# A change to a kernel

A Trainium2 kernel in raw Bass. Each change is traced through the code before it is run; then its result is given, and at the end why.

## The inputs

From the reference program:

~~~python
D_MODEL = 1024
BATCH = 1
SEQ = 256
DEPTH = 2
HGRN_HEADS = 4
HGRN_HEAD_DIM = 128
HGRN_WIDTH = HGRN_HEADS * HGRN_HEAD_DIM
HGRN_CHUNK = 64
SB_HEADS = 8
SB_HEAD_DIM = 64
SB_WIDTH = SB_HEADS * SB_HEAD_DIM
SB_BLOCK = 128
FFN_DIM = 3584
N_EXPERTS = 8
TOP_K = 2
RMS_EPS = 1e-6
IN_WIDTH = 4 * HGRN_WIDTH + 3 * SB_WIDTH + 2 * D_MODEL
GRID_W = 64
CTX_LEN = 256
HEAD_DIM = 64
MIX_WIDTH = D_MODEL
GROUP_WIDTH = MIX_WIDTH // 2
N_Q_HEADS = GROUP_WIDTH // HEAD_DIM
N_KV_HEADS = N_Q_HEADS // 4
KV_WIDTH = N_KV_HEADS * HEAD_DIM
HYENA_WIDTH = GROUP_WIDTH
HYENA_ORDER = 2
HYENA_SHORT_CONV = 3
HYENA_EMB = 33
HYENA_HIDDEN = 64
HYENA_DECAY_TARGET = 1e-2
HYENA_SHORT_DECAY_PCT = 0.3
HYENA_LONG_DECAY_PCT = 1.5
Q_BLOCK = 128
WINDOW = 128
NA_ROWS = 8
NA_COLS = 16
ROPE_THETA = 10000.0
EPS = 1e-6
NEG_INF = -1e30
N_EVEN = (DEPTH + 1) // 2
N_ODD = DEPTH // 2
EVEN_SPLITS = (GROUP_WIDTH, KV_WIDTH, KV_WIDTH, (HYENA_ORDER + 1) * HYENA_WIDTH, GROUP_WIDTH, HYENA_WIDTH)
def setup_inputs(seed=0):
    out = dict(first_inputs(seed))
    for name, value in second_inputs(seed + 1).items():
        if name != "x":
            out[name + "_2"] = value
    return out
def setup_inputs(seed=0):
    import zlib
    import numpy as np
    out = dict(_drawn_inputs(seed))
    spreads = {}
    factors = {'hgrn_lb_logits': 2.962,
     'hgrn_out_norm': 2.982,
     'glob_q_norm_2': 8.0,
     'glob_k_norm_2': 8.0,
     'hy_conv_b_2': 2.693,
     'win_q_norm_2': 8.0,
     'win_k_norm_2': 8.0,
     'win_sink_2': 8.0,
     'nat_q_norm_2': 8.0,
     'nat_k_norm_2': 8.0,
     'nat_rpb_2': 38.292}
    for name, (base, spread) in spreads.items():
        noise = np.random.default_rng([zlib.crc32(name.encode()), seed]).standard_normal(out[name].shape)
        drawn = base * np.exp(spread * noise) if base else spread * noise
        out[name] = jnp.asarray(drawn.astype(out[name].dtype))
    for name, factor in factors.items():
        out[name] = (out[name] * factor).astype(out[name].dtype)
    return out
~~~

## The kernel

This version passes the check below. Parts that the changes do not touch are left out, as marked.

~~~python
from contextlib import ExitStack
import numpy as np
import concourse.bass as bass
from concourse import mybir
F32 = mybir.dt.float32
F32R = mybir.dt.float32r
BF16 = mybir.dt.bfloat16
I32 = mybir.dt.int32
ACT = mybir.ActivationFunctionType
ALU = mybir.AluOpType
AX = mybir.AxisListType
P = 128
D = 1024
KD = D // P
S = 256
F = 3584
E = 8
PW = 2048
# ... lines 19 to 25 left out
ADA = 12
OUTP = 4
FSTEP = F // 256
FFN = 3 * FSTEP
LAYER1 = IN1 + OUTP + OUTP
BLOCK1 = LAYER1 + FFN + LAYER1 + E * FFN
# ... lines 32 to 42 left out
S_MIX, S_FFN, S_FIN, S_NG, S_ON, S_LB, S_QK, S_CW, S_CB, S_SINK, S_ADA, S_ROUT, S_COND, S_HYP = np.cumsum(
# ... lines 44 to 92 left out
def two_blocks(nc, panels, x_in, ctx_in, consts_in, small_in, dft_in, decay_in, pos_in, w1_in, w2_in, w3_in,
               skip_in, rpb_in, out):
    stack = ExitStack()
    with stack:
        def sb(name, words, parts=P, dt=F32):
            return stack.enter_context(nc.sbuf_tensor(name, [parts, words], dt))
        sems = {}
        def sem(name):
            if name not in sems:
                sems[name] = stack.enter_context(nc.semaphore(name))
            return sems[name]
        seen = {}
        def nth(eng, name, k=1):
            key = (eng.engine, name)
            seen[key] = seen.get(key, 0) + k
            return seen[key]
# ... lines 109 to 113 left out
        hT = sb("hT", KD * 512)
        at_proj = nc.sbuf_base
        proj = sb("proj", 26 * 512)
        at_yT = nc.sbuf_base
        yT = sb("yT", KD * 512)
        at_arena = nc.sbuf_base
        arena = sb("arena", 9728)
# ... lines 121 to 127 stand in the diff
        stat = sb("stat", 16)
        rt = sb("rt", 400)
        zrow = sb("zrow", 640, dt=BF16)
        ps = stack.enter_context(nc.psum_tensor("ps", [P, 8, 512], F32))
        def over(name, at, first, words):
            return nc.alloc_sbuf_tensor_at(name, [P, words], F32R, offset=at + 4 * first)[:, :]
# ... lines 134 to 143 left out
        h_parts = over("h_parts", at_hT, 0, KD * 512).rearrange("p (k n) -> p k n", k=KD)
        y_parts = over("y_parts", at_yT, 0, KD * 512).rearrange("p (k n) -> p k n", k=KD)
        N_high = (over("N_high_even", at_arena, 6144, PW), over("N_high_odd", at_proj, 22 * 512, PW))
        def wide_high(p, a, b):
            at = (1, 3, 0)[p % 3] * PW
            return P_high[:, at + a:at + b]
# ... lines 150 to 152 left out
        h3 = hT[:, :].rearrange("p (k n) -> p k n", k=KD)
        y3 = yT[:, :].rearrange("p (k n) -> p k n", k=KD)
        x3 = xT[:, :].rearrange("p (k n) -> p k n", k=KD)
# ... lines 156 to 161 stand in the diff
            return ps[:, b:b + n, :].rearrange("p b n -> p (b n)")
        def slot(p, a, b):
            s = p % RING
            return ring[:, s * PW + a:s * PW + b]
# ... lines 166 to 170 left out
        def attention_units(layer):
            us = []
            def gqa(c, half, qt, stream, kind):
                r = slice(half * 64, half * 64 + 64)
                first = 0 if stream == 0 else 2
# ... lines 176 to 230 left out
        DONE = sem("panels_multiplied")
# ... lines 232 to 235 left out
        def _(sp):
# ... lines 237 to 239 left out
            sp.dma_start(xT[:, :], x_in).then_inc(sem("inputs_landed"), 16)
            sp.dma_start(sml[:, :], small_in).then_inc(sem("inputs_landed"), 16)
            sp.dma_start(cst[:, :], consts_in).then_inc(sem("inputs_landed"), 16)
            for s in range(RING):
                load(s, s)
            sp.dma_start(cT[:, :], ctx_in).then_inc(sem("context_landed"), 16)
            full = PANELS // RING
            with sp.Fori(1, full) as r:
                for s in range(RING):
                    sp.wait_ge(DONE, r * RING + (s - RING + 1))
# ... lines 250 to 254 left out
        def _(pe):
            at = [0]
            def mm(o, w, m, start, stop, skip=False):
                return nc.tensor.matmul(o, w, m, start=start, stop=stop, skip_group_check=skip)
            def landed(p, rounds=0):
                pe.wait_ge(LANDED[p % RING], 16 * (p // RING + 1) + rounds * 16)
            def take():
                p = at[0]
                at[0] += 1
                landed(p)
                return p
# ... lines 266 to 271 left out
            def norm(streams=1):
                pe.wait_ge(sem("squares_ready"), nth(pe, "squares_ready"))
                for s in range(streams):
                    for k in range(KD):
                        last = mm(bank(0)[:, s * S:(s + 1) * S], K(K_1024), h3[:, k, s * S:(s + 1) * S],
                                  k == 0, k == KD - 1)
                last.then_inc(sem("mean_square_ready"), 1)
# ... lines 279 to 289 left out
                pe.wait_ge(sem("wide_panel_split"), nth(pe, "wide_panel_split"))
# ... lines 291 to 507 left out
            def compact_expert(p0, e):
# ... lines 509 to 511 left out
                def up(p, b, count):
# ... lines 513 to 516 left out
                    last.then_inc(DONE, 1)
# ... lines 518 to 523 left out
                def down(p, f, count, hidden):
# ... lines 525 to 531 left out
                    last.then_inc(DONE, 1)
# ... lines 533 to 564 left out
            pe.wait_ge(sem("inputs_landed"), 48)
            for layer in range(2):
# ... lines 567 to 576 left out
                else:
                    router()
                    many = pe.value_load(crowded[0:1, 0:1], min_val=0, max_val=1)
                    with pe.If(many == 1):
                        with pe.Fori(0, E) as e:
                            ffn(at[0], e)
                    with pe.Else():
                        with pe.Fori(0, E) as e:
                            compact_expert(at[0], e)
# ... lines 586 to 613 stand in the diff
                        for cs in range(2):
                            for tb in range(2):
                                last = mm(bank(4 + 2 * m + cs),
# ... lines 617 to 641 stand in the diff
                def X(k, a, b):
                    return y_parts[:, k, a:b], h_parts[:, k, a:b]
# ... lines 644 to 650 left out
                def mean_square(i):
# ... lines 652 to 655 left out
                    mm(bank(4 + i % 2)[:, 0:n], K(K_BD), qk_square(i)[:, 0:n], True, True) \
                        .then_inc(sem("qk_mean_square"), 1)
                pe.wait_ge(sem("h_mod_split"), nth(pe, "h_mod_split", 2 * KD))
# ... lines 659 to 666 stand in the diff
                        pe.wait_ge(sem("pair_copied"), nth(pe, "pair_copied"))
# ... lines 668 to 686 left out
                    last.then_inc(DONE, 1)
# ... lines 688 to 696 left out
            def hyena():
                nat = yT[:, :]
                for j in range(8):
# ... lines 700 to 704 left out
                    for c in range(4):
# ... lines 706 to 711 stand in the diff
                        z = nat[:, s * 1024:(s + 1) * 1024]
                        if o == 1 and s == 0:
                            pe.wait_ge(sem("hyena_z_ready"), nth(pe, "hyena_z_ready"))
                        for m in range(2):
                            for cs in range(2):
                                for tb in range(2):
# ... lines 718 to 723 stand in the diff
                            if s:
# ... lines 725 to 730 left out
                        else:
                            if s:
                                pe.wait_ge(sem("hyena_y_done"), nth(pe, "hyena_y_done"))
                            for c in range(4):
                                for j in range(4):
                                    kc, cs = j // 2, j % 2
                                    last = mm(bank(4 + c // 2)[:, (c % 2) * S:(c % 2 + 1) * S],
# ... lines 738 to 743 stand in the diff
                n = len(us)
# ... lines 745 to 774 left out
                pe.wait_ge(sem("o_gated"), nth(pe, "o_gated", 2))
# ... lines 776 to 783 stand in the diff
                            last = mm(bank(2 * j + m)[:, 0:n], slot(q, k * 256 + m * P, k * 256 + (m + 1) * P),
                                      y3[:, k, 0:n], k == 0, k == KD - 1)
# ... lines 786 to 794 stand in the diff
                attend(layer)
                out2(layer)
        @block.scalar
        def _(act):
            chain = [0]
            def step(ins):
                chain[0] += 1
                ins.then_inc(sem("scalar_steps"), 1)
                act.wait_ge(sem("scalar_steps"), chain[0])
            def f(o, i, fn, **kw):
                return nc.scalar.activation(o, i, fn, **kw)
            panel = [0]
            def multiplied(k):
# ... lines 808 to 813 stand in the diff
                    act.wait_ge(sem("x_done"), nth(act, "x_done"))
                if streams == 2:
                    act.wait_ge(sem("context_landed"), 16)
                    step(f(h3[:, :, 0:S], x3, ACT.Square))
# ... lines 818 to 825 stand in the diff
            def wide_part(p):
                act.wait_ge(LANDED[p % RING], 16 * (p // RING + 1))
                if p > 2:
                    act.wait_ge(DONE, p - 2)
                f(wide_high(p, 0, PW), ring[:, (p % RING) * PW:(p % RING + 1) * PW], ACT.Copy) \
# ... lines 831 to 862 left out
            def hgrn(layer):
                q, kk = arena[:, 0:1024], arena[:, 1024:2048]
                e0 = arena[:, 3072:4096]
                E = [e0, arena[:, 4096:5120]]
# ... lines 867 to 876 left out
                f(e0, e0, ACT.Ln, bias=ones1).then_inc(sem("forget_log_ready"), 1)
                act.wait_ge(sem("key_exponent_ready"), nth(act, "key_exponent_ready"))
                f(kk, e0, ACT.Exp).then_inc(sem("hgrn_key_ready"), 1)
                if layer == 1:
                    act.wait_ge(sem("forget_abs_ready"), nth(act, "forget_abs_ready"))
                    step(f(e0, e0, ACT.Exp))
                    f(e0, e0, ACT.Ln, bias=ones1).then_inc(sem("forget_log_ready"), 1)
                for lv in range(8):
# ... lines 885 to 887 left out
                    f(v[:, :, 0, :], v[:, :, 0, :], ACT.Exp, scale=-1.0).then_inc(sem("level_decay_ready"), 1)
                act.wait_ge(sem("level_scores_ready"), nth(act, "level_scores_ready", 9))
                f(arena[:, 8192:8704], bank(4), ACT.Copy).then_inc(sem("cross_copied"), 1)
# ... lines 891 to 894 left out
                f(E[1][:, 512:1024], bank(7), ACT.Sqrt, bias=eps1).then_inc(sem("hgrn_root_ready"), 1)
                f(proj[:, GA * S:(GA + 16) * S], proj[:, GA * S:(GA + 16) * S], ACT.Sigmoid) \
                    .then_inc(sem("gates_ready"), 1)
            def stick():
                act.wait_ge(sem("hgrn_done"), nth(act, "hgrn_done"))
                f(y_parts[:, 0:4, S:512], y3[:, 0:4, 0:S], ACT.Copy).then_inc(sem("y_parts_high"), 1)
                for g in range(2):
# ... lines 902 to 906 left out
                    f(L, L, ACT.Ln, bias=ones1).then_inc(sem("stick_log_ready"), 1)
# ... lines 908 to 911 left out
                    f(y_parts[:, 4 + 2 * g:6 + 2 * g, S:512], bank(4 + g).rearrange("p (c n) -> p c n", c=2),
                      ACT.Copy).then_inc(sem("y_parts_high"), 1)
            def ffn(p0, e=0):
                sg = [arena[:, 0:512], arena[:, 512:1024]]
                def silu(p, f_, more):
                    act.wait_ge(DONE, more + (p + 1))
                    f(sg[f_ % 2], bank(f_ % 2), ACT.Silu).then_inc(sem("gate_silu_ready"), 1)
# ... lines 919 to 923 left out
            def high_part(p, before, rounds):
                act.wait_ge(LANDED[p % RING], rounds * 16 + 16 * (p // RING + 1))
                act.wait_ge(DONE, before + (p - 2))
                f(split(W_high, p, 0, PW), ring[:, (p % RING) * PW:(p % RING + 1) * PW], ACT.Copy) \
                    .then_inc(sem("panel_high"), 1)
            def silu_and_high(p0, e, before, n, src, made):
                sg = [arena[:, 0:n], arena[:, 512:512 + n]]
                eF, eR = e * FFN, e * (FFN // RING)
                def silu(p, f_, more):
                    act.wait_ge(DONE, more + (p + 1))
                    f(sg[f_ % 2], bank(f_ % 2)[:, 0:n], ACT.Silu).then_inc(sem("gate_activated"), 1)
                def hidden(f_, count):
                    act.wait_ge(sem(made), count)
                    a = (f_ % 2) * 512
                    f(hid_high[:, a:a + n], src(f_), ACT.Copy).then_inc(sem("hidden_high"), 1)
# ... lines 939 to 951 left out
            def dense_layer(p0):
                for k in range(KD):
                    act.wait_ge(sem("h_ready"), nth(act, "h_ready"))
                    f(h_high[:, k * S:(k + 1) * S], h3[:, k, 0:S], ACT.Copy).then_inc(sem("h_high_ready"), 1)
# ... lines 956 to 958 left out
            def compact_expert(p0, e):
                act.wait_ge(sem("tokens_gathered"), e + 1)
                f(xe_high[:, :], bank(2, 2), ACT.Copy).then_inc(sem("tokens_high"), 1)
                high_part(p0 + 1, e * FFN, e * (FFN // RING))
                silu_and_high(p0, e, e * FSTEP, 256, lambda f_: bank(6)[:, 0:S], "hidden_turned")
# ... lines 964 to 969 stand in the diff
                hgrn(layer)
                stick()
                mix_out()
                norm(between=None if layer else lambda: high_part(panel[0], 0, 0))
                if layer == 0:
                    dense_layer(panel[0])
                    panel[0] += FFN
                else:
                    act.wait_ge(sem("router_max_ready"), nth(act, "router_max_ready"))
                    for tb in range(2):
                        ins = f(rt[:, 16 + 8 * tb:24 + 8 * tb], rt[:, 8 * tb:8 * tb + 8], ACT.Exp,
                                bias=rt[:, 34 + tb:35 + tb])
# ... lines 982 to 985 left out
                    f(hN, bank(0, 4), ACT.Copy).then_inc(sem("h_tokens_copied"), 1)
                    act.wait_ge(sem("slot_weights_ready"), nth(act, "slot_weights_ready"))
                    f(G[:, S:], bank(4, 4), ACT.Copy).then_inc(sem("slot_weights_copied"), 1)
# ... lines 989 to 1004 left out
            act.dma_start(proj[:, 8192:9216], decay_in).then_inc(sem("filter_tables_landed"), 16)
# ... lines 1006 to 1013 stand in the diff
                    dst = proj[0:64, 2304:2560] if _ == 0 else proj[0:64, 2560:2816]
                    f(dst, src, ACT.Sin).then_inc(sem("filter_hidden_ready"), 1)
                for o in range(2):
# ... lines 1017 to 1039 stand in the diff
                    c, n = chunks[i][0:2]
                    f(qk_square(i)[:, 0:n], proj[:, c * 512:c * 512 + n], ACT.Square).then_inc(sem("qk_squared"), 1)
                def root(i):
                    if i >= 2:
                        act.wait_ge(sem("qk_normed"), qk_done[0] + i - 1)
                    act.wait_ge(sem("qk_mean_square"), nth(act, "qk_mean_square"))
                    n = chunks[i][1]
                    f(qk_root(i)[:, 0:n], bank(4 + i % 2)[:, 0:n], ACT.Sqrt, bias=eps1).then_inc(sem("qk_root_ready"), 1)
                for p in range(IN2):
                    multiplied(1)
                    if p + 2 < IN2:
                        narrow_part(p0, p + 2)
                    b = 2 * (p % 2)
                    wide = layer == 0 or p in (2, 5, 6, 7, 8)
                    o = proj[:, 2 * p * 512:(2 * p + 2) * 512]
                    i = bank(b, 2)
                    if not wide:
                        o = o.rearrange("q (a n) -> q a n", a=2)[:, :, 0:S]
                        i = i.rearrange("q (a n) -> q a n", a=2)[:, :, 0:S]
                    f(o, i, ACT.Silu if p >= 9 else ACT.Copy).then_inc(sem("pair_copied"), 1)
                    for c in range(len(chunks)):
                        if squares[c] == p:
                            root(c)
                    if any(squares[c] == p + 1 for c in range(len(chunks))):
                        act.wait_ge(sem("pair_copied"), IN2 * layer + p + 1)
                    for c in range(len(chunks)):
                        if squares[c] == p + 1:
                            square(c)
                qk_done[0] += len(chunks)
            def hyena():
                nat = yT[:, :]
                for j in range(8):
                    act.wait_ge(sem("natural_ready"), nth(act, "natural_ready"))
                    f(nat[:, j * 512:(j + 1) * 512], bank(j % 2), ACT.Copy).then_inc(sem("natural_copied"), 1)
            def attend(layer):
                us = attention_units(layer)
                n = len(us)
                def turned_copy(j):
# ... lines 1078 to 1081 left out
                    f(probsT(j)[:, 0:kk], bank(2 + j % 2)[:, 0:kk], ACT.Copy).then_inc(sem("probsT_ready"), 1)
# ... lines 1083 to 1109 left out
                        turned_copy(i - 2)
# ... lines 1111 to 1120 stand in the diff
                            src = bass.AP(rpb_in.tensor, h * 465 + (7 - r) * 31 + 15 - 63, [[1, 64], [31, 4], [1, 64]])
# ... lines 1122 to 1134 stand in the diff
            act.dma_start(out, xT[:, :]).then_inc(sem("out_stored"), 16)
            act.wait_ge(sem("out_stored"), 16)
        @block.gpsimd
        def _(pool):
            pool.memset(zrow[:, :], 0.0).then_inc(sem("accumulators_free"), 1)
            for layer in range(2):
                k = arena[:, 1024:2048]
                for lv in range(8):
# ... lines 1143 to 1147 left out
                    E = arena[:, 3072 + (lv % 2) * 1024:][:, 0:1024]
# ... lines 1149 to 1162 left out
        def _(dve):
            chain = [0]
            def step(ins):
                chain[0] += 1
                ins.then_inc(sem("vector_steps"), 1)
                dve.wait_ge(sem("vector_steps"), chain[0])
            V = nc.vector
            panel = [0]
            def multiplied(k):
                panel[0] += k
                dve.wait_ge(DONE, panel[0])
            def signal(ins, name):
                ins.then_inc(sem(name), 1)
                made[name] = made.get(name, 0) + 1
                dve.wait_ge(sem(name), made[name])
            made = {}
            def announce(name):
                dve.sem_inc(sem(name), 1)
                made[name] = made.get(name, 0) + 1
            def norm(col, out3=None, name="h_ready", between=None):
                if between:
                    between()
                dve.wait_ge(sem("root_ready"), nth(dve, "root_ready"))
                step(V.reciprocal(rstd[:, 0:S], rstd[:, 0:S]))
                for k in range(KD):
                    o = h3[:, k, 0:S] if out3 is None else out3[:, k, :]
                    ins = V.scalar_tensor_tensor(o, x3[:, k, :], sml[:, col + k:col + k + 1], rstd[:, 0:S],
                                                 ALU.mult, ALU.mult)
                    if out3 is None:
                        signal(ins, name)
                    elif k < KD - 1:
                        step(ins)
                    else:
                        signal(ins, name)
            def wide_part(p):
                dve.wait_ge(sem("wide_panel_high"), nth(dve, "wide_panel_high"))
                V.tensor_tensor(wide_low(p, 0, PW), ring[:, (p % RING) * PW:(p % RING + 1) * PW],
                                wide_high(p, 0, PW).bitcast(F32), ALU.subtract).then_inc(sem("wide_panel_split"), 1)
# ... lines 1201 to 1219 left out
            def hgrn(layer):
                q, kk, b = arena[:, 0:1024], arena[:, 1024:2048], arena[:, 2048:3072]
                e0, lf = arena[:, 3072:4096], arena[:, 4096:5120]
                E = [e0, lf]
# ... lines 1224 to 1286 left out
                for j in range(2):
# ... lines 1288 to 1292 left out
                    ins = V.tensor_tensor(y3[:, 2 * j:2 * j + 2, 0:S], t.rearrange("p (a n) -> p a n", a=2),
# ... lines 1294 to 1326 left out
            def mix_out():
# ... lines 1328 to 1345 left out
                for j in range(OUTP):
                    multiplied(1)
                    o = xT[:, j * 512:(j + 1) * 512]
                    ins = V.tensor_tensor(o, o, bank(j), ALU.add)
# ... lines 1350 to 1407 left out
            dve.wait_ge(sem("inputs_landed"), 48)
            for layer in range(2):
# ... lines 1410 to 1415 left out
                if layer == 0:
                    dense_layer(panel[0])
                    panel[0] += FFN
                    for j in range(4):
                        o = xT[:, j * 512:(j + 1) * 512]
                        ins = V.tensor_tensor(o, o, bank(4 + j), ALU.add)
# ... lines 1422 to 1456 left out
            for tb in range(2):
                ins = V.tensor_tensor(dg[:, :, tb, :], K(K_ID).unsqueeze(1).to_broadcast([P, 8, P]),
# ... lines 1459 to 1484 left out
            def compact_expert(p0, e):
                first = e * FFN + FFN
# ... lines 1487 to 1493 left out
            def add_rows(count):
                for j in range(4):
                    dve.wait_ge(sem("rows_spread"), count + (j + 1))
                    o = xT[:, j * 512:(j + 1) * 512]
                    V.tensor_tensor(o, o, bank(6 + j % 2), ALU.add).then_inc(sem("rows_added"), 1)
                dve.wait_ge(sem("rows_added"), count + 4)
            def dense_expert(e):
# ... lines 1501 to 1508 left out
                V.tensor_tensor(xT[:, :], xT[:, :], arena[:, 6144:8192], ALU.add).then_inc(sem("expert_added"), 1)
# ... lines 1510 to 1521 left out
            announce("combine_free")
            announce("x_done")
            norm(S_FIN, out3=x3, name="x_done")
            def hyena_filters():
                dve.wait_ge(sem("filter_tables_landed"), nth(dve, "filter_tables_landed", 16 * 7))
                arg = proj[0:64, 2944:3200]
# ... lines 1528 to 1534 stand in the diff
                    step(V.tensor_scalar(turn, turn, 12582912.0, None, ALU.subtract))
                    for part in (6.28125, 0.0019350051879882812, 3.019916050561733e-07):
                        step(V.scalar_tensor_tensor(arg, turn, -part, arg, ALU.mult, ALU.add))
                    signal(V.tensor_scalar(arg, arg, 3.1415925, -3.1415925, ALU.min, ALU.max), "filter_phase_ready")
                for o in range(2):
                    dve.wait_ge(sem("filter_taps_sum"), nth(dve, "filter_taps_sum"))
# ... lines 1541 to 1552 stand in the diff
                            t = arena[:, ((o * 2 + m) * 2 + cs) * 512:][:, 0:512]
                            step(V.tensor_tensor(t, bank(4 + 2 * m + cs), rn, ALU.mult))
# ... lines 1555 to 1589 stand in the diff
                    if p + 2 < IN2:
                        narrow_part(p0, p + 2)
# ... lines 1592 to 1605 left out
            def short_conv(j):
                hu = proj[:, (C_HU + j) * 512:(C_HU + j + 1) * 512]
                t = arena[:, 8192 + (j % 2) * 512:8704 + (j % 2) * 512]
                src, dst = (a.rearrange("p (s t) -> p s t", s=2) for a in (hu, t))
# ... lines 1610 to 1616 left out
            def narrow_part(p0, p):
                q = p0 + p
                dve.wait_ge(sem("wide_panel_high"), nth(dve, "wide_panel_high"))
                V.tensor_tensor(wide_low(q, 0, PW), ring[:, (q % RING) * PW:(q % RING + 1) * PW],
                                N_high[p % 2].bitcast(F32), ALU.subtract).then_inc(sem("wide_panel_split"), 1)
# ... lines 1622 to 1668 left out
            def attend(layer):
# ... lines 1670 to 1676 left out
                for i in range(n + 4):
# ... lines 1678 to 1697 left out
                    if 1 <= i <= n:
# ... lines 1699 to 1702 left out
                        step(V.reciprocal(rs, stat[:, 8 + j % 4:9 + j % 4]))
                        signal(V.tensor_scalar(pr, pr, rs, None, ALU.mult), "probs_ready")
                    if i >= 4:
                        u = us[i - 4]
                        dve.wait_ge(sem("o_ready"), nth(dve, "o_ready"))
                        o = bank(4 + (i - 4) % 2)[u["half"] * 64:u["half"] * 64 + 64, 0:P]
# ... lines 1709 to 1714 stand in the diff
                        for s, dst in enumerate((x3, c3)[:2 - layer]):
# ... lines 1716 to 1730 stand in the diff
    n = w.shape[1] // 256
    return w.reshape(KD, P, n, 256).transpose(2, 1, 0, 3).reshape(n, P, PW)
# ... lines 1733 to 1738 left out
def kernel(**inputs):
# ... lines 1740 to 1743 left out
    at = 0
    def put(block):
        nonlocal at
        panels[at:at + len(block)] = block
        at += len(block)
# ... lines 1749 to 1757 left out
    for layer in range(2):
# ... lines 1759 to 1763 left out
        for j in range(2):
            put(A[j:j + 1])
            put(B[j:j + 1])
        put(_columns(a["w_out"][layer]))
        if layer == 0:
            put_ffn(a["dense_w_gate"][0], a["dense_w_up"][0], a["dense_w_down"][0])
        else:
# ... lines 1771 to 1782 stand in the diff
    assert at == PANELS
# ... lines 1784 to 1798 left out
    both = np.stack([a["c_2"][0], a["c_ctx_2"]])
# ... lines 1800 to 1815 left out
~~~

## The check

Each version is built for the chip and then run in the instruction-level simulator with its race detector on. The run must end, and the outputs must be finite and agree with the reference within bounds. A version can fail by a data race, a semaphore race, a deadlock, NaN or inf, wrong values, a read of memory that it has not written, or a refusal by the build. The simulator fills memory that was never written with NaN and refuses most reads of bytes that still belong to an earlier tile.

## Change 1, to the kernel above

~~~diff
--- before.py
+++ after.py
@@ -121,7 +121,7 @@
         cst = sb("cst", K_N)
         sml = sb("sml", S_N)
         rstd = sb("rstd", 512)
-        ada = sb("ada", 48)
+        ada_both = sb("ada", 96)
         ada_a = sb("ada_a", 16)
         cond = sb("cond", 16)
         lbs = sb("lbs", 32)
@@ -156,6 +156,11 @@
         c3 = cT[:, :].rearrange("p (k n) -> p k n", k=KD)
         ones1 = cst[:, K_ONE:K_ONE + 1]
         eps1 = cst[:, K_EPS:K_EPS + 1]
+        ADA_BANK = (1, 6)
+        def ada(layer, a, b):
+            return ada_both[:, 48 * layer + a:48 * layer + b]
+        def ada_rows(i):
+            return arena[32 * (i % 3):32 * (i % 3) + 2, 8704 + (i // 3) * 512:9216 + (i // 3) * 512]
         def K(at, n=P):
             return cst[:, at:at + n]
         def bank(b, n=1):
@@ -586,28 +591,52 @@
                         pe.wait_ge(sem("rows_copied"), E + 1)
                         scatter(E, 4 * E)
                     at[0] += E * FFN
-            norm()
+            def conditioning(layer, first, last_p):
+                for p in range(first, last_p):
+                    q = take()
+                    r = 32 * (p // 2 % 3)
+                    o = bank(ADA_BANK[layer] + p // 6)[r:r + 2, (p % 2) * 256:(p % 2 + 1) * 256]
+                    for k in range(KD):
+                        last = mm(o, cond[:, 2 * k:2 * k + 2], slot(q, k * 256, (k + 1) * 256), k == 0, k == KD - 1)
+                    last.then_inc(DONE, 1)
+            def conditioning_turn(layer):
+                pe.wait_ge(sem("ada_rows_copied"), nth(pe, "ada_rows_copied", 3))
+                for c in range(24):
+                    r = 32 * (c // 4 % 3)
+                    last = nc.tensor.transpose(bank(ADA_BANK[layer])[:, 2 * c:2 * c + 2],
+                                               ada_rows(c // 4)[:, (c % 4) * P:(c % 4 + 1) * P],
+                                               cst[r:r + 2, K_ID + r:K_ID + r + 2])
+                last.then_inc(sem("ada_turned"), 1)
             def hyena_filters():
                 h1 = proj[0:64, 2304:2560]
                 h2 = proj[0:64, 2560:2816]
+                conditioning(0, 2, 6)
                 pe.wait_ge(sem("filter_tables_landed"), nth(pe, "filter_tables_landed", 16 * 7))
-                mm(bank(1)[0:64, 0:S], proj[0:33, 2816:2880], proj[0:33, 2048:2304], True, True) \
+                mm(bank(4)[0:64, 0:S], proj[0:33, 2816:2880], proj[0:33, 2048:2304], True, True) \
                     .then_inc(sem("filter_hidden_sum"), 1)
+                conditioning(0, 6, 7)
                 pe.wait_ge(sem("filter_hidden_ready"), nth(pe, "filter_hidden_ready"))
-                mm(bank(1)[0:64, 0:S], proj[0:64, 2880:2944], h1, True, True).then_inc(sem("filter_hidden_sum"), 1)
+                mm(bank(4)[0:64, 0:S], proj[0:64, 2880:2944], h1, True, True).then_inc(sem("filter_hidden_sum"), 1)
+                conditioning(0, 7, 9)
                 pe.wait_ge(sem("filter_hidden_ready"), nth(pe, "filter_hidden_ready"))
                 for o in range(2):
                     if o:
+                        conditioning_turn(0)
                         pe.wait_ge(sem("filter_spectrum_ready"), nth(pe, "filter_spectrum_ready"))
                     for tb in range(2):
                         for d in range(2):
-                            last = mm(bank(tb * 2 + d), h2[:, tb * P:(tb + 1) * P],
+                            last = mm(bank(4 + tb * 2 + d), h2[:, tb * P:(tb + 1) * P],
                                       proj[0:64, (o * 2 + d) * 512:(o * 2 + d + 1) * 512], True, True)
                     last.then_inc(sem("filter_taps_sum"), 1)
+                    if o == 0:
+                        conditioning(0, 9, 11)
                     pe.wait_ge(sem("taps_squared"), nth(pe, "taps_squared"))
                     for j in range(4):
-                        last = mm(bank(4), K(K_ONE), proj[:, 9216 + j * 512:9216 + (j + 1) * 512], j == 0, j == 3)
+                        last = mm(bank(3), K(K_ONE), proj[:, 9216 + j * 512:9216 + (j + 1) * 512], j == 0, j == 3)
                     last.then_inc(sem("taps_energy_ready"), 1)
+                    if o == 0:
+                        conditioning(0, 11, 12)
+                        norm(2)
                     pe.wait_ge(sem("taps_combined"), nth(pe, "taps_combined"))
                     pe.wait_ge(sem("taps_rnorm_ready"), nth(pe, "taps_rnorm_ready"))
                     for m in range(2):
@@ -617,25 +646,7 @@
                                           arena[:, 4096 + cs * 512 + tb * S + m * P:][:, 0:P],
                                           proj[:, 6144 + cs * 1024 + tb * 512:][:, 0:512], tb == 0, tb == 1)
                     last.then_inc(sem("spectrum_sum"), 1)
-                pe.wait_ge(sem("filter_spectrum_ready"), nth(pe, "filter_spectrum_ready"))
-            def adaln():
-                if at[0] == BLOCK1:
-                    pe.wait_ge(sem("cond_ready"), nth(pe, "cond_ready"))
-                else:
-                    pe.wait_ge(sem("ada_done"), nth(pe, "ada_done"))
-                for p in range(ADA):
-                    if p == ADA // 2:
-                        norm(2)
-                    q = take()
-                    for k in range(KD):
-                        last = mm(bank(1 + p // 2)[0:2, (p % 2) * 256:(p % 2 + 1) * 256], cond[:, 2 * k:2 * k + 2],
-                                  slot(q, k * 256, (k + 1) * 256), k == 0, k == KD - 1)
-                    last.then_inc(DONE, 1)
-                pe.wait_ge(sem("ada_rows_copied"), nth(pe, "ada_rows_copied"))
-                for c in range(24):
-                    last = nc.tensor.transpose(bank(7)[:, 2 * c:2 * c + 2], arena[0:2, 6144 + c * P:][:, 0:P],
-                                               cst[0:2, K_ID:K_ID + 2])
-                last.then_inc(sem("ada_turned"), 1)
+                nth(pe, "filter_spectrum_ready")
             def project2(layer):
                 chunks = qk_chunks(layer)
                 squares, swaps = qk_turns(layer)
@@ -659,8 +670,7 @@
                 for p in range(IN2):
                     q = at[0]
                     at[0] += 1
-                    if p != 1:
-                        pe.wait_ge(sem("wide_panel_split"), nth(pe, "wide_panel_split", 1 if p else 2))
+                    pe.wait_ge(sem("wide_panel_split"), nth(pe, "wide_panel_split"))
                     W2 = lambda a, b: (N_high[p % 2][:, a:b], wide_low(q, a, b))
                     b = 2 * (p % 2)
                     if p >= 2:
@@ -706,6 +716,7 @@
                         last = nc.tensor.transpose(bank(j % 2)[:, c * P:(c + 1) * P],
                                                    proj[:, (C_HU + part * 4 + c) * 512 + tb * P:][:, 0:P], K(K_ID))
                     last.then_inc(sem("natural_ready"), 1)
+                conditioning(1, 0, 2)
                 pe.wait_ge(sem("natural_copied"), nth(pe, "natural_copied", 2))
                 for o in range(2):
                     for s in range(2):
@@ -718,6 +729,7 @@
                                     last = mm(bank(2 * m + cs), arena[:, 4096 + cs * 512 + tb * S + m * P:][:, 0:P],
                                               z[:, tb * 512:(tb + 1) * 512], tb == 0, tb == 1)
                         last.then_inc(sem("z_spectrum_ready"), 1)
+                        conditioning(1, 2 + 2 * (2 * o + s), 4 + 2 * (2 * o + s))
                         pe.wait_ge(sem("y_spectrum_ready"), nth(pe, "y_spectrum_ready"))
                         Y = hT[:, s * 2048:(s + 1) * 2048]
                         if o == 0:
@@ -738,6 +750,7 @@
                                               Y[:, j * 512 + c * P:j * 512 + (c + 1) * P],
                                               arena[:, 5120 + cs * 512 + kc * S:][:, 0:S], j == 0, j == 3)
                         last.then_inc(sem("hyena_inverse_ready"), 1)
+                conditioning(1, 10, 12)
                 pe.wait_ge(sem("hyena_y_done"), nth(pe, "hyena_y_done"))
             def attend(layer):
                 us = attention_units(layer)
@@ -776,8 +789,12 @@
                 nth(pe, "probs_scaled_exp", 2)
             def out2(layer):
                 n = 512 if layer == 0 else S
+                if layer == 0:
+                    conditioning_turn(1)
                 pe.wait_ge(sem("y2_ready"), nth(pe, "y2_ready"))
                 for j in range(OUTP):
+                    if layer == 0 and j == 3:
+                        pe.wait_ge(sem("ada_taken"), 2)
                     q = take()
                     for m in range(2):
                         for k in range(KD):
@@ -786,9 +803,13 @@
                     last.then_inc(DONE, 1)
             pv_count = [0]
             qk_done = [0]
+            pe.wait_ge(sem("cond_ready"), nth(pe, "cond_ready"))
+            conditioning(0, 0, 2)
+            norm()
             hyena_filters()
             for layer in range(2):
-                adaln()
+                if layer:
+                    norm(2)
                 project2(layer)
                 if layer == 0:
                     hyena()
@@ -808,6 +829,11 @@
                 panel[0] += k
                 act.wait_ge(DONE, panel[0])
             def norm(first=False, streams=1, between=None):
+                norm_squares(first, streams)
+                if between:
+                    between()
+                norm_root(streams)
+            def norm_squares(first, streams):
                 if first:
                     act.wait_ge(sem("inputs_landed"), 48)
                 else:
@@ -818,8 +844,7 @@
                     f(h3[:, :, S:512], c3, ACT.Square).then_inc(sem("squares_ready"), 1)
                 else:
                     f(h3[:, :, 0:S], x3, ACT.Square).then_inc(sem("squares_ready"), 1)
-                if between:
-                    between()
+            def norm_root(streams):
                 act.wait_ge(sem("mean_square_ready"), nth(act, "mean_square_ready"))
                 n = streams * S
                 f(rstd[:, 0:n], bank(0)[:, 0:n], ACT.Sqrt, bias=eps1).then_inc(sem("root_ready"), 1)
@@ -964,6 +989,8 @@
                 high_part(p0 + FFN, e * FFN, e * (FFN // RING))
                 act.wait_ge(DONE, e * FFN + (p0 + FFN))
                 f(yS, bank(4, 2), ACT.Copy).then_inc(sem("rows_copied"), 1)
+            act.wait_ge(sem("inputs_landed"), 48)
+            f(cond[:, :], sml[:, S_COND:S_COND + 16], ACT.Silu).then_inc(sem("cond_ready"), 1)
             for layer in range(2):
                 norm(first=layer == 0, between=lambda: wide_part(panel[0]))
                 project1()
@@ -1006,8 +1033,19 @@
             act.dma_start(proj[:, 11776:12800], skip_in.partition_broadcast(P)) \
                .then_inc(sem("filter_tables_landed"), 16)
             act.dma_start(arena[:, 4096:6144], dft_in).then_inc(sem("filter_tables_landed"), 16)
-            f(cond[:, :], sml[:, S_COND:S_COND + 16], ACT.Silu).then_inc(sem("cond_ready"), 1)
+            def conditioning_rows(layer):
+                b = ADA_BANK[layer]
+                for r in range(3):
+                    o = arena[32 * r:32 * r + 2, 8704:9728].rearrange("p (b n) -> p b n", b=2)
+                    f(o, ps[32 * r:32 * r + 2, b:b + 2, :], ACT.Copy).then_inc(sem("ada_rows_copied"), 1)
+            def modulated_high(layer):
+                for k in range(KD):
+                    for s in range(2):
+                        act.wait_ge(sem("h_scaled"), nth(act, "h_scaled"))
+                        f(y_parts[:, k, s * S:(s + 1) * S], h3[:, k, s * S:(s + 1) * S], ACT.Identity,
+                          bias=ada(layer, 2 * k + s, 2 * k + s + 1)).then_inc(sem("h_mod_high"), 1)
             def hyena_filters():
+                norm_squares(False, 2)
                 for _ in range(2):
                     act.wait_ge(sem("filter_phase_ready"), nth(act, "filter_phase_ready"))
                     src = proj[0:64, 2944:3200]
@@ -1017,23 +1055,25 @@
                     act.wait_ge(sem("taps_ready"), nth(act, "taps_ready"))
                     f(proj[:, 9216:11264], proj[:, 4096:6144], ACT.Square).then_inc(sem("taps_squared"), 1)
                     act.wait_ge(sem("taps_energy_ready"), nth(act, "taps_energy_ready"))
-                    f(proj[:, 11264:11776], bank(4), ACT.Sqrt, bias=eps1).then_inc(sem("taps_root_ready"), 1)
+                    f(proj[:, 11264:11776], bank(3), ACT.Sqrt, bias=eps1).then_inc(sem("taps_root_ready"), 1)
+                    if o == 0:
+                        norm_root(2)
+                        act.wait_ge(DONE, panel[0])
+                        conditioning_rows(0)
+                        modulated_high(0)
+                    else:
+                        narrow_part(panel[0], 0)
+                        act.wait_ge(sem("filter_spectrum_ready"), 2)
+                        narrow_part(panel[0], 1)
             def narrow_part(p0, p):
                 q = p0 + p
                 act.wait_ge(LANDED[q % RING], 16 * (q // RING + 1))
-                act.wait_ge(DONE, q - 1)
+                if p >= 2:
+                    act.wait_ge(DONE, q - 1)
                 f(N_high[p % 2], ring[:, (q % RING) * PW:(q % RING + 1) * PW], ACT.Copy) \
                     .then_inc(sem("wide_panel_high"), 1)
             def project2(layer):
                 p0 = panel[0]
-                narrow_part(p0, 1)
-                act.wait_ge(sem("ada_turned"), nth(act, "ada_turned"))
-                narrow_part(p0, 0)
-                for k in range(KD):
-                    for s in range(2):
-                        act.wait_ge(sem("h_scaled"), nth(act, "h_scaled"))
-                        f(y_parts[:, k, s * S:(s + 1) * S], h3[:, k, s * S:(s + 1) * S], ACT.Identity,
-                          bias=ada[:, 2 * k + s:2 * k + s + 1]).then_inc(sem("h_mod_high"), 1)
                 chunks = qk_chunks(layer)
                 squares, _ = qk_turns(layer)
                 def square(i):
@@ -1111,10 +1151,12 @@
                 act.wait_ge(sem("o_ready"), nth(act, "o_ready", 2))
             exps = [0]
             qk_done = [0]
+            panel[0] += ADA
             hyena_filters()
             for layer in range(2):
-                panel[0] += ADA
                 if layer == 1:
+                    narrow_part(panel[0], 0)
+                    narrow_part(panel[0], 1)
                     act.wait_ge(sem("y2_ready"), nth(act, "y2_ready"))
                     for h in range(8):
                         for r in range(4):
@@ -1122,13 +1164,14 @@
                             dst = arena[(r % 2) * 64:(r % 2) * 64 + 64, (h * 2 + r // 2) * S:(h * 2 + r // 2 + 1) * S]
                             act.dma_start(dst.rearrange("p (a b) -> p a b", a=4), src) \
                                .then_inc(sem("position_bias_landed"), 16)
-                norm(streams=2)
-                act.wait_ge(DONE, panel[0])
-                f(arena[0:2, 6144:9216], ps[0:2, 1:7, :].rearrange("p b n -> p (b n)"), ACT.Copy) \
-                    .then_inc(sem("ada_rows_copied"), 1)
+                    norm(streams=2)
+                    modulated_high(1)
                 project2(layer)
                 if layer == 0:
                     hyena()
+                    panel[0] += ADA
+                    act.wait_ge(DONE, panel[0])
+                    conditioning_rows(1)
                 attend(layer)
                 panel[0] += OUTP
             act.wait_ge(sem("x_done"), nth(act, "x_done", 1))
@@ -1528,7 +1571,7 @@
                 turn = proj[0:64, 3200:3456]
                 for n in range(2):
                     dve.wait_ge(sem("filter_hidden_sum"), nth(dve, "filter_hidden_sum"))
-                    step(V.tensor_scalar(arg, bank(1)[0:64, 0:S], sml[0:64, S_HYP + n:S_HYP + n + 1],
+                    step(V.tensor_scalar(arg, bank(4)[0:64, 0:S], sml[0:64, S_HYP + n:S_HYP + n + 1],
                                          sml[0:64, S_HYP + 2:S_HYP + 3], ALU.add, ALU.mult))
                     step(V.tensor_scalar(turn, arg, 1.0 / (2 * PI), None, ALU.mult))
                     step(V.tensor_scalar(turn, turn, 12582912.0, None, ALU.add))
@@ -1541,12 +1584,18 @@
                     for tb in range(2):
                         d = proj[:, 8192 + tb * 512:8192 + (tb + 1) * 512].unsqueeze(1).to_broadcast([P, 2, 512])
                         step(V.tensor_tensor(proj[:, 4096 + tb * 1024:4096 + (tb + 1) * 1024]
-                                             .rearrange("p (d n) -> p d n", d=2), ps[:, 2 * tb:2 * tb + 2, :], d,
+                                             .rearrange("p (d n) -> p d n", d=2), ps[:, 4 + 2 * tb:6 + 2 * tb, :], d,
                                              ALU.mult))
                     signal(V.memset(proj[0:1, 4608:5120], 0.0), "taps_ready")
+                    if o:
+                        modulated_low(0)
+                        narrow_part(panel[0], 0)
                     dve.wait_ge(sem("taps_root_ready"), nth(dve, "taps_root_ready"))
                     rn = proj[:, 11264:11776]
                     signal(V.reciprocal(rn, rn), "taps_rnorm_ready")
+                    if o == 0:
+                        dve.wait_ge(sem("root_ready"), nth(dve, "root_ready"))
+                        step(V.reciprocal(rstd[:, :], rstd[:, :]))
                     dve.wait_ge(sem("spectrum_sum"), nth(dve, "spectrum_sum"))
                     for m in range(2):
                         for cs in range(2):
@@ -1555,35 +1604,45 @@
                             if cs == 0:
                                 step(V.tensor_tensor(t, t, proj[:, 11776 + o * 512:11776 + (o + 1) * 512], ALU.add))
                     announce("filter_spectrum_ready")
-            def modulate(layer):
-                dve.wait_ge(sem("context_landed"), 16)
-                panel[0] += ADA
-                p0 = panel[0]
-                dve.wait_ge(sem("root_ready"), nth(dve, "root_ready"))
-                step(V.reciprocal(rstd[:, :], rstd[:, :]))
-                narrow_part(p0, 1)
+                    if o == 0:
+                        panel[0] += ADA
+                        condition(0)
+                        scale(0)
+                    else:
+                        narrow_part(panel[0], 1)
+            def condition(layer):
                 dve.wait_ge(sem("ada_turned"), nth(dve, "ada_turned"))
-                step(V.tensor_tensor(ada[:, :].rearrange("p (c s) -> p c s", s=2),
-                                     bank(7)[:, 0:48].rearrange("p (c s) -> p c s", s=2),
-                                     sml[:, S_ADA + 24 * layer:S_ADA + 24 * layer + 24].unsqueeze(2)
-                                     .to_broadcast([P, 24, 2]), ALU.add))
+                signal(V.tensor_tensor(ada(layer, 0, 48).rearrange("p (c s) -> p c s", s=2),
+                                       bank(ADA_BANK[layer])[:, 0:48].rearrange("p (c s) -> p c s", s=2),
+                                       sml[:, S_ADA + 24 * layer:S_ADA + 24 * layer + 24].unsqueeze(2)
+                                       .to_broadcast([P, 24, 2]), ALU.add), "ada_taken")
                 g = sml[:, S_NG + layer * KD:S_NG + (layer + 1) * KD].unsqueeze(2).to_broadcast([P, KD, 2])
                 step(V.scalar_tensor_tensor(ada_a[:, :].rearrange("p (c s) -> p c s", s=2),
-                                            ada[:, 16:32].rearrange("p (c s) -> p c s", s=2), 1.0, g,
+                                            ada(layer, 16, 32).rearrange("p (c s) -> p c s", s=2), 1.0, g,
                                             ALU.add, ALU.mult))
+            def scale(layer):
+                dve.wait_ge(sem("context_landed"), 16)
                 for k in range(KD):
                     for s, src in enumerate((x3, c3)):
                         V.scalar_tensor_tensor(h3[:, k, s * S:(s + 1) * S], src[:, k, :],
                                                ada_a[:, 2 * k + s:2 * k + s + 1], rstd[:, s * S:(s + 1) * S],
                                                ALU.mult, ALU.mult).then_inc(sem("h_scaled"), 1)
-                narrow_part(p0, 0)
+            def modulated_low(layer):
                 for k in range(KD):
                     for s in range(2):
                         dve.wait_ge(sem("h_mod_high"), nth(dve, "h_mod_high"))
                         a = slice(s * S, (s + 1) * S)
-                        V.scalar_tensor_tensor(h_parts[:, k, a], h3[:, k, a], ada[:, 2 * k + s:2 * k + s + 1],
+                        V.scalar_tensor_tensor(h_parts[:, k, a], h3[:, k, a],
+                                               ada(layer, 2 * k + s, 2 * k + s + 1),
                                                y_parts[:, k, a].bitcast(F32), ALU.add, ALU.subtract) \
                             .then_inc(sem("h_mod_split"), 1)
+            def project2(layer):
+                p0 = panel[0]
+                if layer:
+                    dve.wait_ge(sem("root_ready"), nth(dve, "root_ready"))
+                    step(V.reciprocal(rstd[:, :], rstd[:, :]))
+                    scale(1)
+                    modulated_low(1)
                 chunks = qk_chunks(layer)
                 squares, swaps = qk_turns(layer)
                 for p in range(IN2):
@@ -1709,6 +1768,10 @@
                         signal(V.tensor_tensor(u["y"], o, u["gate"], ALU.mult), "o_gated")
                 announce("y2_ready")
             def out2(layer):
+                if layer == 0:
+                    condition(1)
+                    narrow_part(panel[0] + OUTP, 0)
+                    narrow_part(panel[0] + OUTP, 1)
                 for j in range(OUTP):
                     multiplied(1)
                     for m in range(2):
@@ -1716,15 +1779,15 @@
                             c = 2 * j + m
                             step(V.scalar_tensor_tensor(
                                 dst[:, c, :], bank(c)[:, s * S:(s + 1) * S],
-                                ada[:, 32 + 2 * c + s:33 + 2 * c + s], dst[:, c, :], ALU.mult, ALU.add))
+                                ada(layer, 32 + 2 * c + s, 33 + 2 * c + s), dst[:, c, :], ALU.mult, ALU.add))
                 announce("x_done")
-                announce("ada_done")
             hyena_filters()
             for layer in range(2):
-                modulate(layer)
+                project2(layer)
                 panel[0] += IN2
                 if layer == 0:
                     hyena()
+                    panel[0] += ADA
                 attend(layer)
                 out2(layer)
 def _columns(w):
@@ -1771,12 +1834,14 @@
             for e in range(E):
                 put_ffn(a["moe_w_gate"][0, e], a["moe_w_up"][0, e], a["moe_w_down"][0, e])
     heads = np.arange(512).reshape(2, 4, 64).transpose(1, 0, 2).reshape(-1)
+    put(_columns(a["w_ada_2"][0]))
     for layer in range(2):
-        put(_columns(a["w_ada_2"][layer]))
         cols = np.arange(3328)
         cols[0:512] = heads
         cols[2304:2816] = 2304 + heads
         put(_columns(a["w_in_2"][layer][:, cols]))
+        if layer == 0:
+            put(_columns(a["w_ada_2"][1]))
         rows = np.arange(1024)
         rows[0:512] = heads
         put(_columns(a["w_out_2"][layer][rows]))
~~~

### Trace

1. Hunks in order.
- `ada` becomes `ada_both` (96 words), with helpers `ada(layer,a,b)`, `ADA_BANK=(1,6)` and `ada_rows`.
- PE gets `conditioning` and `conditioning_turn`. Filter matmuls move to bank 4, taps to banks 4-7, energy to bank 3. `norm(2)` moves into filter order 0, and `adaln` goes.
- PE `project2` waits one split per panel. Layer 1 conditioning is spread through `hyena`, its turn is in `out2`, and `ada_taken` guards j=3.
- ACT: `norm` is split, `cond` is made early, `conditioning_rows` and `modulated_high` are new, and `narrow_part` 0 and 1 are hoisted.
- DVE: `condition`, `scale` and `modulated_low` replace `modulate`.
- Host: panel order is ada0, in0, ada1, out0, in1, out1.

2. Does PE take panels in the host order? `conditioning(0,...)` covers 0-2, 2-6, 6-7, 7-9, 9-11, 11-12: twelve. `project2(0)` takes IN2=3328/256=13. In `hyena`: 0-2, then 2-4, 4-6, 6-8, 8-10 for (o,s), then 10-12: twelve. `out2` takes 4. This equals the host order.
ACT adds ADA before `hyena_filters`, and again after `hyena`. DVE adds ADA inside o=0 and after `hyena`. The indices agree on all three engines.

3. Layout of the rows. Group i=p//2 goes to row 32*(i%3) in bank ADA_BANK+i//3, half p%2. p=0: row 0, bank 1, columns 0-255. p=7: i=3, row 0, bank 2, columns 256-511. p=11: i=5, row 64, bank 2.
`conditioning_rows` copies three row pairs over two banks into arena 8704:9728. `ada_rows(5)` is partition 64, columns 9216:9728, which matches. The transpose of c=23 reads its last 128 columns with `cst[64:66, K_ID+64:K_ID+66]`, a 2x2 identity on the same partitions. Starts 0, 32 and 64 are legal tile positions.

4. Accumulation. A start clears a bank's bits over the quadrants written, as the Trainium skill's PSUM page states. p=0 and p=1 share bank 1 and quadrant 0, but each group of eight closes before the next opens. Norm, filter and energy matmuls in between use banks 0, 4-7 and 3. No partial sum is disturbed.

5. Is `cond` made before use? ACT waits `inputs_landed` 48, writes `cond`, and increments `cond_ready`. PE waits 1 before `conditioning(0,0,2)`. That call writes bank 1 before the final `norm()`. Bank 1's last printed reader is the gate activation of the last expert, and the down matmuls need its hidden values. `add_rows` reads banks 6 and 7. No printed conflict.

6. Banks in the filters. DVE reads bank 4 before `filter_phase_ready`, ACT then signals `filter_hidden_ready`, and PE rewrites. Taps in 4-7 are read by DVE before `taps_ready`. PE's spectrum writes to 4-7 follow `taps_squared`, which follows `taps_ready`. For o=1 the taps follow `filter_spectrum_ready`, announced after DVE's stepped reads. Bank 3 at o=1 follows `taps_rnorm_ready` of o=0.

7. Can the filter phase deadlock? At o=0, ACT waits `taps_energy_ready`, then `mean_square_ready`. PE gives energy, `conditioning(0,11,12)`, then `norm(2)`, whose squares ACT issued first.
ACT waits DONE and copies rows (+3), then waits `h_scaled`. DVE gives that after `spectrum_sum` and `ada_turned`. PE reaches `spectrum_sum` through `taps_rnorm_ready`, already announced, and `taps_combined`, whose producer is left out. At o=1 it does `conditioning_turn(0)` with count 3 met. Nothing cycles.
At o=1 DVE signals `taps_ready`, then `modulated_low(0)`, whose highs ACT has issued, then waits for ACT's narrow 0, which ACT issues after `taps_energy_ready`. PE needs only `taps_squared`. ACT's narrow 1 waits `filter_spectrum_ready` 2, which DVE announces before its own narrow 1. This runs out cleanly.

8. Does the hoisted `narrow_part` overwrite live tables? `N_high[0]` is arena 6144:8192. Filters use arena 0:4096 and 4096:6144. `N_high[1]` is proj 11264:13312, over `rn` and the skip table; the wait for 2 holds it until DVE has read both. The place of `wide_low` is left out, so no overlap can be read from the lines.

9. PE lost its last `filter_spectrum_ready` wait. `project2` p=0 writes banks 0 and 1. DVE's read of bank 1 in `condition(0)` precedes `h_scaled`, hence `h_mod_split`, which PE waits for. `mean_square` uses banks 4 and 5, still read by DVE for spectrum 1; but it needs `qk_squared`, issued by ACT after its own wait for 2. ACT's first write to proj has the same predecessor. The dropped wait is covered.

10. Normalisation. `norm_squares` takes one `x_done`, as the old layer 0 norm did. `norm_root` writes `rstd`; DVE waits `root_ready`, takes a 512-wide reciprocal with a step, then `scale(0)` overwrites h3 after PE has read the squares. `modulated_high` waits each `h_scaled`; `modulated_low` waits each `h_mod_high` before writing `h_parts` over h3. Sixteen each per layer, and PE waits 2*KD=16.

11. Layer 1 conditioning inside `hyena`. Its banks are 6 and 7; spectra use 0-3, inverse 4 and 5. `conditioning_rows(1)` waits DONE through p=11, then writes arena 8704:9728. The short-convolution temporary 8704:9216 feeds the natural transposes; the wait before them is left out. Attention's `probs` and `probsT`, and DVE's last `hyena` scratch, are left out too, so whether they touch 8704:9728 or banks 6 and 7 cannot be settled.

12. `out2(0)`. PE waits `ada_rows_copied` 3+3=6 and transposes into bank 6 columns 0-47. Output panels j=0,1,2 use banks 0-5; j=3 uses 6 and 7 and waits `ada_taken` 2, which `condition(1)` signals after reading bank 6.
DVE then waits for ACT's narrow 0 and 1 of layer 1. Their panels sit 4 and 5 places past the first output panel, and loading them needs DONE only of panels before the output panels. PE has completed those before it reaches `out2`. ACT reaches the narrows before its `y2_ready` and `x_done` waits. No cycle.

13. Hoisted narrows of layer 1: ACT has passed the attention tail's `o_ready` wait, so the PE products are done. DVE's remaining work there is bank times gate; the attention gates are chunks 18-21, while `N_high[1]` covers 22-25, the hyena gates, read earlier. `ada(0,32..)` stays intact while `condition(1)` fills words 48-95: separate halves, so the gated residual of layer 0 is right.

14. The forecast is a pass. The riskiest printed access is `project2` reusing banks and proj without PE's old spectrum wait, closed by `act.wait_ge(sem("filter_spectrum_ready"), 2)`. Residual doubt lies in left-out scratch at arena 8704:9728 and banks 6 and 7 during attention.

Verdict before the run: it passes the check (chance of passing: 73 in 100).

### Result

The version failed with a data race.

~~~text
PsumBankConflict: PSUM bank conflict (core 0): PE WRITE(ps) and the earlier PE WRITE(ps) both use PSUM bank 1, partitions 0-31, and nothing orders them: the earlier instruction is PE instruction #12567 and engine PE is only synchronized with PE instructions through #12555. PSUM collision: two Tensor Engine matmuls from different row tiles (stationary operands at SBUF partitions 0 and 32, tiling mode 32x128) write the same PSUM bank quadrant (partitions 0-127 and 0-127) without ordering. The PE array runs different row tiles of one tiling mode concurrently; on trn2 this is NRT error 1004 (PSUM_COLLISION) at 4 or more fp32 columns per matmul and silently wrong sums at 1-2 columns.
Prior Instruction I-5035 :  PE Matmult out=[dt.float32@ps_set+518:[[4096, 128], [1, 2]]] in=[dt.float32@cst_set:[[3521, 2], [1, 2]], dt.float32@arena_set+9088:[[9728, 2], [1, 128]]] start_tensor_calc=True stop_tensor_calc=True is_transpose=True tile_size=(32, 128) tile_position=(0, 0) 
Current Instruction I-5036 :  PE Matmult out=[dt.float32@ps_set+520:[[4096, 128], [1, 2]]] in=[dt.float32@cst_set+112704:[[3521, 2], [1, 2]], dt.float32@arena_set+320000:[[9728, 2], [1, 128]]] start_tensor_calc=True stop_tensor_calc=True is_transpose=True tile_size=(32, 128) tile_position=(32, 0) 
~~~

## Trying a fix

The message names two transposes of `conditioning_turn(0)`. Prior I-5035 writes `ps_set+518` = 512 + 2*3, so c=3 in bank 1, with operands at partition 0. Current I-5036 writes +520, c=4, with operands at partition 32: 32*3521 + 32 = 112704 and 32*9728 + 8704 = 320000. The change put the rows at partitions 0, 32 and 64, so r = 32 * (c // 4 % 3) changes row tile every four transposes while all 24 write one bank. Queue order does not separate row tiles. A repair needs a completion wait at each change of row tile. Grouping the columns by r leaves three groups; each raises `ada_turned` and PE waits for it, so DVE must count three. Separate banks would also disturb `condition` and the guard before j=3. The shared helper mends layer 1, bank 6, as well.

~~~diff
--- before.py
+++ after.py
@@ -602,10 +602,12 @@
             def conditioning_turn(layer):
                 pe.wait_ge(sem("ada_rows_copied"), nth(pe, "ada_rows_copied", 3))
-                for c in range(24):
-                    r = 32 * (c // 4 % 3)
-                    last = nc.tensor.transpose(bank(ADA_BANK[layer])[:, 2 * c:2 * c + 2],
-                                               ada_rows(c // 4)[:, (c % 4) * P:(c % 4 + 1) * P],
-                                               cst[r:r + 2, K_ID + r:K_ID + r + 2])
-                last.then_inc(sem("ada_turned"), 1)
+                for r in (0, 32, 64):
+                    for c in range(24):
+                        if 32 * (c // 4 % 3) == r:
+                            last = nc.tensor.transpose(bank(ADA_BANK[layer])[:, 2 * c:2 * c + 2],
+                                                       ada_rows(c // 4)[:, (c % 4) * P:(c % 4 + 1) * P],
+                                                       cst[r:r + 2, K_ID + r:K_ID + r + 2])
+                    last.then_inc(sem("ada_turned"), 1)
+                    pe.wait_ge(sem("ada_turned"), nth(pe, "ada_turned"))
             def hyena_filters():
                 h1 = proj[0:64, 2304:2560]
@@ -1612,5 +1614,5 @@
                         narrow_part(panel[0], 1)
             def condition(layer):
-                dve.wait_ge(sem("ada_turned"), nth(dve, "ada_turned"))
+                dve.wait_ge(sem("ada_turned"), nth(dve, "ada_turned", 3))
                 signal(V.tensor_tensor(ada(layer, 0, 48).rearrange("p (c s) -> p c s", s=2),
                                        bank(ADA_BANK[layer])[:, 0:48].rearrange("p (c s) -> p c s", s=2),
~~~

Each row tile's eight transposes complete before the next tile starts, in both layers. PE waits for 1, 2, 3 and then 4, 5, 6, all raised by its own earlier instructions, so no cycle arises; DVE waits for 3 and then 6. Columns and values stay the same, and no semaphore is added. The remaining risk is a later fault hidden by this one: left-out scratch near arena 8704:9728, the place of `wide_low`, or the hoisted splits. Chance of passing: 80 in 100.

The patched version gave wrong values.

~~~text
output 0 (1, 256, 1024): relative error 2.154e-01 (under 2e-2 is asked for); farthest at (0, 236, 10): -0.9630993008613586 for -6.372104644775391
~~~

### A second try, on top of the first

The first patch closed the row-tile fault: PsumBankConflict is gone, and a second fault that it hid shows. Relative error 2.154e-01, with no race, points to well-ordered instructions reading replaced data. Panel order, column mapping and `ada` halves recount correctly. The weak place is layer 1: `conditioning_rows(1)` fills arena 8704:9728 before `attend(0)`, but `conditioning_turn(1)` reads it only in `out2`. The old code copied and turned rows after attention. Attention scratch (`probs`, `probsT`) is left out; it likely reaches 8704:9728 and replaces the rows, ordered by attention's own semaphores. The repair must end the rows' life before attention: turn them after `hyena()`, let `condition(1)` take bank 6, and make PE wait for `ada_taken` before attending. Moving the rows elsewhere needs space that no printed line shows free. Layer 0 turns its rows within the filters, before attention.

~~~diff
--- before.py
+++ after.py
@@ -792,10 +792,6 @@
             def out2(layer):
                 n = 512 if layer == 0 else S
-                if layer == 0:
-                    conditioning_turn(1)
                 pe.wait_ge(sem("y2_ready"), nth(pe, "y2_ready"))
                 for j in range(OUTP):
-                    if layer == 0 and j == 3:
-                        pe.wait_ge(sem("ada_taken"), 2)
                     q = take()
                     for m in range(2):
@@ -816,4 +812,6 @@
                 if layer == 0:
                     hyena()
+                    conditioning_turn(1)
+                    pe.wait_ge(sem("ada_taken"), 2)
                 attend(layer)
                 out2(layer)
@@ -1772,5 +1770,4 @@
             def out2(layer):
                 if layer == 0:
-                    condition(1)
                     narrow_part(panel[0] + OUTP, 0)
                     narrow_part(panel[0] + OUTP, 1)
@@ -1791,4 +1788,5 @@
                     hyena()
                     panel[0] += ADA
+                    condition(1)
                 attend(layer)
                 out2(layer)
~~~

The rows are now turned and taken into `ada` words 48:96 before attention begins, so its scratch may reuse 8704:9728. ACT's copy needs only DONE, PE then turns, and DVE takes bank 6 after its `hyena`; no cycle appears, and `ada_taken` still reaches 2. `ada_a` is free after `scale(0)`. The doubt is that the overlap is inferred: the rows may instead replace data made before attention, or a hoisted `narrow_part` may be at fault. Chance of passing: 58 in 100.

The patched version passed the check.

The pass confirms that turning layer 1's rows before `attend(0)` removes the wrong values. Which scratch replaced them rests on left-out lines, and the patched version was not run on a chip. It cures both faults and gives up the turn beside `out2`: PE now waits for `condition(1)` before attention. "The repair must end the rows' life before attention" is too strong: rows kept where attention writes nothing would also survive. The first try's "A repair needs a completion wait at each change of row tile" is too strong as well: a separate bank for each row tile, with the reader changed to match, would also keep the writes apart.

## Why change 1 failed

The rule on row tiles is in the Trainium skill's PSUM page: different row tiles may not access one PSUM bank at once, and software must synchronise them. Before the change every transpose of `adaln` read `arena[0:2, ...]` and `cst[0:2, K_ID:K_ID + 2]`, one row tile.

The second rule is about lifetime: waits can order every access and still let another value replace one that has yet to be read. In the old code ACT filled the rows and the transposes of `adaln` turned them next, with no attention between the two. That attention's left-out scratch takes the place of layer 1's rows remains likely: the pass fits it, but shows no address.

A chip is at risk from the row tiles: that page reports silently wrong sums at 1-2 columns, and each output here has 2. That these transposes in particular go wrong is not run.

The trace in hindsight. Step 3 stopped too early: "Starts 0, 32 and 64 are legal tile positions." Each is legal alone, but the step never asked whether transposes at different positions share a bank. Step 4 looked only at accumulation bits of `conditioning`, whose stationary `cond[:, 2 * k:2 * k + 2]` spans all 128 partitions. Step 12 repeats the omission with "transposes into bank 6 columns 0-47".

Running the loop would have shown it: r goes 0, 32, 64, 0, 32, 64, changing at c=4, 8, 12, 16 and 20, always into one bank. The only wait, for `ada_rows_copied`, precedes the loop, and the only increment follows it. Queue order on PE is not enough, for the PE array runs different row tiles of one tiling mode concurrently, as the message says.

Step 14 named `project2` as the riskiest printed access, which the loop of `conditioning_turn` was. Its residual doubt about arena 8704:9728 during attention, first raised in step 11, pointed at the likely second fault. Yet step 12 followed the turn in `out2(0)` without asking whether the rows were still whole, and the forecast stayed a pass.

To carry over. When a change moves the operands of PE matmuls or transposes to different 32-partition starts, list each one's row tile, tiling mode and output bank quadrant, and look for a completion wait or an explicit drain wherever the row tile changes within one tiling mode and one bank quadrant. When it also moves a write earlier than its read, list every phase in between and what scratch that phase writes: full ordering does not keep the value alive.
